# A change to a kernel

A Trainium2 kernel in Tile for eight cores. Each change is traced through the code before it is run; then its result is given, and at the end why.

## The inputs

From the reference program:

~~~python
D_MODEL = 1024
BATCH = 1
SEQ = 256
DEPTH = 2
GRID_W = 64
HEAD_DIM = 64
BRANCH_WIDTH = 512
N_BRANCHES = 4
FOURIER_GROUPS = 8
FOURIER_GROUP_DIM = BRANCH_WIDTH // FOURIER_GROUPS
GQA_Q_HEADS = 8
GQA_KV_HEADS = 2
MLSTM_HEADS = 4
MLSTM_HEAD_DIM = BRANCH_WIDTH // MLSTM_HEADS
MLSTM_CHUNK = 128
DIFF_HEADS = 4
DIFF_QK_DIM = 64
DIFF_V_DIM = 2 * DIFF_QK_DIM
REL_BUCKETS = 32
REL_MAX_DIST = 128
Q_BLOCK = 128
D_FF = 2816
CONV_W = 3
ROPE_BASE = 10000.0
EPS = 1e-6
A_W = BRANCH_WIDTH
B_Q_W = GQA_Q_HEADS * HEAD_DIM
B_KV_W = GQA_KV_HEADS * HEAD_DIM
C_W = BRANCH_WIDTH
C_GATE_W = 4 * MLSTM_HEADS
D_QK_W = DIFF_HEADS * 2 * DIFF_QK_DIM
D_V_W = DIFF_HEADS * DIFF_V_DIM
GATE_W = N_BRANCHES * D_MODEL
SPLIT_WIDTHS = (A_W, B_Q_W, B_KV_W, B_KV_W, C_W, C_W, C_W, C_W, C_GATE_W, D_QK_W, D_QK_W, D_V_W, GATE_W)
IN_WIDTH = A_W + B_Q_W + 2 * B_KV_W + 4 * C_W + C_GATE_W + 2 * D_QK_W + D_V_W + GATE_W
kernel_name = 'hybrid_fourier_gqa_mlstm_diffattn_encoder'
def setup_float32(seed: int = 0) -> dict:
    key = jax.random.key(0)
    ks = jax.random.split(key, 17)
    nrm = lambda k, shape: jax.random.normal(k, shape, F32)
    gate_base = jnp.array([0.0, 3.0, 0.0, 3.0], F32)[None, :, None]
    return {
        'x': nrm(ks[0], (BATCH, SEQ, D_MODEL)),
        'norm_mix_g': 1.0 + 0.02 * nrm(ks[1], (DEPTH, D_MODEL)),
        'w_in': nrm(ks[2], (DEPTH, D_MODEL, IN_WIDTH)) * D_MODEL ** -0.5,
        'mlstm_gate_bias': gate_base + 0.1 * nrm(ks[3], (DEPTH, 4, MLSTM_HEADS)),
        'qk_norm_g': 1.0 + 0.02 * nrm(ks[4], (DEPTH, 2, HEAD_DIM)),
        'mlstm_norm_g': 1.0 + 0.02 * nrm(ks[5], (DEPTH, BRANCH_WIDTH)),
        'diff_lambda': 0.1 * nrm(ks[6], (DEPTH, 4, DIFF_QK_DIM)),
        'diff_norm_g': 1.0 + 0.02 * nrm(ks[7], (DEPTH, DIFF_V_DIM)),
        'rel_bias': 0.5 * nrm(ks[8], (REL_BUCKETS, DIFF_HEADS)),
        'w_branch': nrm(ks[9], (DEPTH, N_BRANCHES, BRANCH_WIDTH, D_MODEL)) * BRANCH_WIDTH ** -0.5,
        'w_out': nrm(ks[10], (DEPTH, D_MODEL, D_MODEL)) * D_MODEL ** -0.5,
        'norm_ffn_g': 1.0 + 0.02 * nrm(ks[11], (DEPTH, D_MODEL)),
        'w_up': nrm(ks[12], (DEPTH, D_MODEL, 2 * D_FF)) * D_MODEL ** -0.5,
        'conv_w': nrm(ks[13], (DEPTH, CONV_W, D_FF)) * CONV_W ** -0.5,
        'conv_b': 0.02 * nrm(ks[14], (DEPTH, D_FF)),
        'w_down': nrm(ks[15], (DEPTH, D_FF, D_MODEL)) * D_FF ** -0.5,
        'final_norm_g': 1.0 + 0.02 * nrm(ks[16], (D_MODEL,)),
    }
def setup_float32(seed=0):
    import zlib
    import numpy as np
    out = dict(_drawn_inputs(seed))
    spreads = {}
    factors = {'qk_norm_g': 8.0,
     'mlstm_norm_g': 6.618,
     'diff_norm_g': 4.496,
     'norm_ffn_g': 2.754,
     'conv_b': 3.888,
     'final_norm_g': 2.871}
    for name, (base, spread) in spreads.items():
        noise = np.random.default_rng([zlib.crc32(name.encode()), seed]).standard_normal(out[name].shape)
        drawn = base * np.exp(spread * noise) if base else spread * noise
        out[name] = __import__('jax').numpy.asarray(drawn.astype(out[name].dtype))
    for name, factor in factors.items():
        out[name] = (out[name] * factor).astype(out[name].dtype)
    return out
def setup_inputs():
    return {k: jnp.asarray(v).astype(jnp.bfloat16) for k, v in setup_float32(0).items()}
~~~

## The kernel

This version passes the check below. Parts that the changes do not touch are left out, as marked.

~~~python
import math
import ml_dtypes
import numpy as np
import concourse.bass as bass
from concourse import mybir
BF = mybir.dt.bfloat16
F32 = mybir.dt.float32
HF = mybir.dt.float16
AF = mybir.ActivationFunctionType
ALU = mybir.AluOpType
AX = mybir.AxisListType
# ... lines 12 to 17 stand in the diff
        "w_branch": (None, None, None, eight),
        "w_out": (None, None, eight),
# ... lines 20 to 23 left out
def _rel_bucket(rel):
# ... lines 25 to 29 left out
        / np.float32(math.log(128 / max_exact)) * np.float32(half - max_exact)
    ).astype(np.int32)
# ... lines 32 to 39 stand in the diff
    ang = 2 * np.pi * np.outer(t, t) / 256.0
    cs, sn = np.cos(ang), np.sin(ang)
# ... lines 42 to 66 left out
        for u, (off, sc) in enumerate([(c * 128, 0.125), (c * 128, 0.125), (0, 1.0), (128, 1.0)]):
# ... lines 68 to 73 left out
    return dict(kb=kb.astype(NB16), kh=kh, hot=hot.astype(NB16))
def kernel(tc, ins, outs):
    nc = tc.nc
    V, S, T, P, D = nc.vector, nc.scalar, nc.tensor, nc.gpsimd, nc.sync
    pid = nc.partition_id()
    vpid = V.partition_id()
    tpid = T.partition_id()
    vc = vpid % 2
# ... lines 82 to 88 left out
    with (
# ... lines 90 to 93 left out
        tc.tile_pool(name="dr", bufs=1, space=bass.MemoryType.DRAM) as dp,
# ... lines 95 to 98 left out
    ):
# ... lines 100 to 103 left out
        X = cp.tile([128, 2, 1024], BF, name="X")
# ... lines 105 to 116 left out
        ones = cp.tile([128, 1], BF, name="ones")
# ... lines 118 to 141 left out
        def load(dst, src, depth=None):
            i = D.dma_start(out=dst, in_=src)
            if depth is not None and len(loads) >= depth:
                tc.add_manual_dep(i.ins, loads[-depth].ins.name,
                                  mybir.DependencyInfo(mybir.DependencyClass.Sync, mybir.DependencyReason.DATA), reason="pace")
            loads.append(i)
        W = [dict() for _ in range(2)]
        def wtile(l, name, shape):
            W[l][name] = wp.tile(shape, BF, name="wu" if name == "wu" else f"{name}{l}")
            return W[l][name]
        def load_cols(dst, l, col, n, depth, split):
            win = ins["w_in"][l].rearrange("(k p) n -> p k n", p=128)
            step = 8 // split
            for k in range(0, 8, step):
                load(dst[:, k:k + step], win[:, k:k + step, bass.ds(col, n)] if not isinstance(col, int) else win[:, k:k + step, col:col + n], depth)
        def load_proj(l, depth, split):
            hh = h * 128
# ... lines 159 to 188 stand in the diff
                load(wo[:, k:k + 4], src[:, k:k + 4], depth)
        def load_ffn(l, depth):
            wu = wtile(l, "wu", [128, 8, 704])
            src = ins["w_up"][l].rearrange("(k p) n -> p k n", p=128)
            for s in range(2):
                for k in range(0, 8, 4):
                    load(wu[:, k:k + 4, s * 352:(s + 1) * 352], src[:, k:k + 4, bass.ds(pid * 352 + s * 2816, 352)], depth)
            wd = wtile(l, "wd", [128, 3, 1024])
# ... lines 197 to 203 stand in the diff
        load_proj(1, 4, 2)
        load_mix(1, 4, 2)
        load_ffn(1, 4)
        def rsq(out_, in_, n):
            P.tensor_tensor(out=out_, in0=in_, in1=mh[:, 0:n], op=ALU.pow)
        mxg = cp.tile([128, 16], F32, name="mxg")
# ... lines 210 to 215 stand in the diff
        hog = cp.tile([128, 2], F32, name="hog")
        dgn = cp.tile([128, 2], F32, name="dgn")
        biasF = cp.tile([128, 256], BF, name="biasF")
        dg = [[[cp.tile([128, 128], BF, name=f"dg{l}{t}{i}") for i in range(3)] for t in range(3)] for l in range(2)]
        lam_init = [0.8 - 0.6 * math.exp(-0.3 * l) for l in range(2)]
        def warm(func):
            j = tp.tile([128, 1], F32, name="warm")
            S.activation(out=j[:], in_=dm[:], func=func)
        def exchange(pay, dst):
            with tc.collective(replica_groups=GROUPS, shared_outs=[dst], sems=1) as cc:
                inc = cc.remote_dma_broadcast_einops(dst, pay, remote_sem=cc.sems[0], repeat="R p f -> S p R f")
                cc.wait_inc(cc.sems[0], inc, acquire=[dst])
        def exchange2(pay, dst, ssq, sdst):
            with tc.collective(replica_groups=GROUPS, shared_outs=[dst, sdst], sems=2) as cc:
                inc = cc.remote_dma_broadcast_einops(dst, pay, remote_sem=cc.sems[0], repeat="R p f -> S p R f")
# ... lines 231 to 249 stand in the diff
                V.tensor_reduce(out=ssq[:], in_=sall[:].rearrange("p r j -> p j r"), axis=AX.X, op=ALU.add)
            ms = ap.tile([128, 2], F32, name="ms")
            V.tensor_scalar(out=ms[:], in0=ssq[:], scalar1=1.0 / 1024, scalar2=EPS, op0=ALU.mult, op1=ALU.add)
# ... lines 253 to 269 stand in the diff
            rsq(ro[:], s2[:], 1)
# ... lines 271 to 286 stand in the diff
            u = st["u"]
            for k in range(8):
                T.matmul(ps, wt[:, k, :], u[:, k, bass.ds(tcc * 128, 128)] if q else u[:, k, :], start=(k == 0), stop=(k == 7))
        def toks(ps, wt, j):
            u = st["u"]
            for k in range(8):
                T.matmul(ps, u[:, k, j * 128:(j + 1) * 128] if j < 2 else u[:, k, bass.ds(tcc * 128, 128)], wt[:, k, :], start=(k == 0), stop=(k == 7))
        def pjt():
            return pj.tile([128, 512], F32, name="j")
# ... lines 296 to 322 stand in the diff
            T.matmul(pcu[:, 0, 1:2], TU, sp[:, 0, 1:2], start=False, stop=True)
# ... lines 324 to 445 stand in the diff
            yield
# ... lines 447 to 510 stand in the diff
            yield
# ... lines 512 to 518 stand in the diff
            py = pb.tile([128, 512], F32, name="b")[:, 0:128]
# ... lines 520 to 533 stand in the diff
            yield
# ... lines 535 to 584 stand in the diff
        T.transpose(ppt, prm[:], ident[0:16, 0:16])
        V.tensor_copy(out=mxg[:], in_=ppt)
        u = ap.tile([128, 8, 256], HF, name="um")
        ssq0 = tp.tile([128, 2], F32, name="ssq0")
        V.memset(ssq0[:], 0.0)
        for g in range(4):
            pt = pj.tile([128, 1024], BF, name="j")[:, 0:512].rearrange("p (a b) -> p a b", a=2)
            for k in range(2):
                kk = g * 2 + k
                for j in range(2):
                    T.transpose(pt[:, k, j * 128:(j + 1) * 128], X[:, j, kk * 128:(kk + 1) * 128], ident)
                if g % 2 == 0 or k == 1:
                    V.tensor_scalar(out=u[:, kk], in0=pt[:, k], scalar1=mxg[:, kk:kk + 1], scalar2=None, op0=ALU.mult)
# ... lines 598 to 602 left out
        V.tensor_copy(out=kf[:, 0:128], in_=kb[:, 0:128])
        V.tensor_copy(out=kf[:, 128:384], in_=kb[:, 768:1024])
        V.memset(ONE, 1.0)
        pt = pc.tile([128, 1024], BF, name="c")[:, 0:256]
        for j in range(2):
            T.transpose(pt[:, j * 128:(j + 1) * 128], X[:, j, bass.ds(tpid * 128, 128)], ident)
        xr = ap.tile([128, 256], F32, name="xr0")
        V.tensor_copy(out=xr[:], in_=pt)
        V.tensor_copy(out=gbf[:].unsqueeze(3), in_=gbias[:].rearrange("p l (g h) -> p l g h", h=4)[:, :, :, bass.ds(vh, 1)])
        warm(AF.Softplus)
        def set_rope(l):
            rg = ropeg[l]
            for u0, gi in ((0, 0), (2, 1)):
                V.tensor_tensor(out=rg[:, u0:u0 + 2, 0, :], in0=rope[:, u0:u0 + 2, 0, :],
                                in1=gb[:, l, gi:gi + 1, :].to_broadcast([128, 2, 64]), op=ALU.mult)
                V.tensor_tensor(out=rg[:, u0:u0 + 2, 1, 0:32], in0=rope[:, u0:u0 + 2, 1, 0:32],
                                in1=gb[:, l, gi:gi + 1, 32:64].to_broadcast([128, 2, 32]), op=ALU.mult)
                V.tensor_tensor(out=rg[:, u0:u0 + 2, 1, 32:64], in0=rope[:, u0:u0 + 2, 1, 32:64],
                                in1=gb[:, l, gi:gi + 1, 0:32].to_broadcast([128, 2, 32]), op=ALU.mult)
# ... lines 622 to 627 stand in the diff
            P.dma_start(out=hbd[:], in_=hbs[:])
            P.dma_start(out=biasF[:], in_=bass.AP(tensor=hbd[:].tensor, offset=hbd[bass.ds(h, 1)].offset, ap=[[1, 128], [1, 256]]))
            yield
            set_rope(0)
# ... lines 632 to 648 stand in the diff
            yield
            ppt = pd.tile([128, 1024], BF, name="d")[:, 0:24]
# ... lines 651 to 653 left out
                V.tensor_copy(out=ccv[0:m, i, :], in_=ppt[0:m, i * 8:(i + 1) * 8])
# ... lines 655 to 660 stand in the diff
                for i in range(3):
# ... lines 662 to 665 left out
        def keep_warm(n):
            ps = pd.tile([128, 512], F32, name="d")
# ... lines 668 to 680 stand in the diff
            warm(AF.Gelu_apprx_tanh)
            MG = ap.tile([128, 8, 256], HF, name="MG")
            exchange(st["acc"][:], MG[:])
            keep_warm(6)
# ... lines 685 to 694 stand in the diff
            _, rc2 = rstd_cols(sall)
            keep_warm(6)
            def up(s, i):
                ps = pjt()[:, 0:256]
                for k in range(8):
# ... lines 700 to 709 stand in the diff
                pcv = pc.tile([128, 512], F32, name="c")[:, 0:256]
# ... lines 711 to 713 left out
                S.activation(out=ge[0:m], in_=pcv[0:m], func=AF.Gelu_apprx_tanh, bias=ccv[0:m, i, 6 + l:7 + l])
                gr = tp.tile([128, 256], F32, name=f"gr{i}")
                V.tensor_tensor(out=gr[0:m], in0=ge[0:m], in1=R2[0:m], op=ALU.mult)
                geR.append(gr)
            def hmul(i):
                V.tensor_tensor(out=hT[0:MM[i], i, :], in0=geR[i][0:MM[i]], in1=lin[i][0:MM[i]], op=ALU.mult)
            lin.append(up(1, 0))
# ... lines 721 to 732 left out
            for i in range(3):
                for g in range(4):
# ... lines 735 to 737 left out
                    if i == 2:
                        if g % 2 == 0:
                            S.copy(out=DP[:, g * 2:g * 2 + 2, :], in_=pds[g])
                        else:
                            V.tensor_copy(out=DP[:, g * 2:g * 2 + 2, :], in_=pds[g])
            DR = ap.tile([128, 8, 256], BF, name="DR")
            with tc.collective(replica_groups=GROUPS, shared_outs=[DR[:]], sems=1) as cc:
                (recv,) = cc.sems
                inc = cc.remote_dma_broadcast_einops(DR[:], DP[:], remote_sem=recv, rearrange="R p S f -> S p R f")
                cc.wait_inc(recv, inc, acquire=[DR[:]])
            keep_warm(6)
            if l == 0:
# ... lines 750 to 759 stand in the diff
                for j in range(2):
                    T.matmul(ps[:, j, :], xr2[:, j * 128:(j + 1) * 128], identf, start=True, stop=False)
                    for k in range(8):
                        T.matmul(ps[:, j, :], DR[:, k, j * 128:(j + 1) * 128], ident, start=False, stop=(k == 7))
                xo = tp.tile([128, 2, 128], BF, name="xo")
                V.tensor_tensor(out=xo[:], in0=ps, in1=gfin[:].unsqueeze(1).to_broadcast([128, 2, 128]), op=ALU.mult)
                sp = tp.tile([128, 2], F32, name="spf")
                jk = tp.tile([128, 2, 128], F32, name="jkf")
                for j in range(2):
                    S.activation(out=jk[:, j, :], in_=ps[:, j, :], func=AF.Square, accum_out=sp[:, j:j + 1])
                FX = ap.tile([128, 8, 256], BF, name="FX")
                sallf = ap.tile([128, 8, 2], F32, name="sallF")
                exchange2(xo[:].rearrange("p a b -> p (a b)"), FX[:], sp[:], sallf[:])
                _, rf = rstd_cols(sallf)
# ... lines 774 to 779 left out
~~~

## The check

Each version is built for the chip and then run in the instruction-level simulator with its race detector on. The run must end, and the outputs must be finite and agree with the reference within bounds. A version can fail by a data race, a semaphore race, a deadlock, NaN or inf, wrong values, a read of memory that it has not written, or a refusal by the build. The simulator fills memory that was never written with NaN and refuses most reads of bytes that still belong to an earlier tile. Tile gives a tile its slot at its first write; tiles of one tag take their slots in the order in which the code first writes them, while other ready work may be reordered; a deadlock over slots is found when the kernel is built.

## Change 1, to the kernel above

~~~diff
--- before.py
+++ after.py
@@ -12,6 +12,7 @@
 GROUPS = [list(range(8))]
 EPS = 1e-6
 NB16 = ml_dtypes.bfloat16
+LOG=[]
 def input_shard_spec():
     eight = ("core_a", "core_b", "hbm")
     return {
@@ -32,8 +33,8 @@
     large = np.minimum(large, half - 1)
     return np.where(rel > 0, half, 0) + np.where(n < max_exact, n, large)
 ORDER = (
-    "r c c c r s c c c s c b b d s c d c d c b b c c d d b a d c b d a b d a b y s s g g g g m m m m",
-    "r c c c r c c c c b b d c d c d c b b c c d d b a d c b d a b d a b y g g g g m m m m",
+    "sssssssssssrrrrqqqqvvvveeccccccccccccccccccccccccccdddddddddddddddddddbbbbbbbbbbbbbbbbbbbbbbbbaaaaaaxggggggggggggymmmmmmmmmmm",
+    "rrrrqqqqvvvveeccccccccccccccccccccccccccdddddddddddddddddddbbbbbbbbbbbbbbbbbbbbbbbbaaaaaaxggggggggggggymmmmmmmmmmm",
 )
 def _tables():
     t = np.arange(256)
@@ -159,30 +160,26 @@
             kv = h // 2 * 64
             wg = wtile(l, "wg16", [128, 8, 16])
             load_cols(wg[:], l, 3328, 16, depth, 1)
-            wC = wtile(l, "wC", [128, 8, 512])
-            wD = wtile(l, "wD", [128, 8, 384])
-            wB = wtile(l, "wB", [128, 8, 256])
-            wA = wtile(l, "wA", [128, 8, 128])
-            def one(w_, i, off):
-                load_cols(w_[:, :, i * 128:(i + 1) * 128], l, hh + off, 128, depth, split)
-            for i, off in enumerate((1792, 1280, 2816)):
-                one(wC, i, off)
-            one(wB, 0, 512)
-            load_cols(wB[:, :, 128:192], l, kv + 1024, 64, depth, 1)
-            load_cols(wB[:, :, 192:256], l, kv + 1152, 64, depth, 1)
-            for i, off in enumerate((3856, 3344)):
-                one(wD, i, off)
-            one(wC, 3, 2304)
-            one(wD, 2, 4368)
-            one(wA, 0, 0)
+            def one(name, off):
+                load_cols(wtile(l, name, [128, 8, 128])[:], l, hh + off, 128, depth, split)
+            one("Ck", 1792)
+            one("Cq", 1280)
+            one("Co", 2816)
+            one("Bq", 512)
+            kvt = wtile(l, "Bkv", [128, 8, 128])
+            load_cols(kvt[:, :, 0:64], l, kv + 1024, 64, depth, 1)
+            load_cols(kvt[:, :, 64:128], l, kv + 1152, 64, depth, 1)
+            one("Dk", 3856)
+            one("Dq", 3344)
+            one("Cv", 2304)
+            one("Dv", 4368)
+            one("A", 0)
         def load_mix(l, depth, split):
-            wg = wtile(l, "wgate", [128, 8, 512])
             for n in GORD:
-                load_cols(wg[:, :, n * 128:(n + 1) * 128], l, pid * 128 + 4880 + n * 1024, 128, depth, split)
-            wb = wtile(l, "wb", [128, 16, 128])
+                load_cols(wtile(l, f"G{n}", [128, 8, 128])[:], l, pid * 128 + 4880 + n * 1024, 128, depth, split)
             src = ins["w_branch"][l].rearrange("n (k p) m -> p (n k) m", p=128)
             for n in GORD:
-                load(wb[:, n * 4:(n + 1) * 4], src[:, n * 4:(n + 1) * 4], depth)
+                load(wtile(l, f"M{n}", [128, 4, 128])[:], src[:, n * 4:(n + 1) * 4], depth)
             wo = wtile(l, "wo", [128, 8, 128])
             src = ins["w_out"][l].rearrange("(k p) m -> p k m", p=128)
             for k in range(0, 8, 4):
@@ -197,7 +194,7 @@
             for i in range(2):
                 load(wd[:, i], ins["w_down"][l, i * 128:(i + 1) * 128], depth)
             load(wd[0:96, 2], ins["w_down"][l, 256:352], depth)
-        GORD = (2, 0, 3, 1)
+        GORD, YORD = (2, 0, 3, 1), (2, 0, 3, 1)
         load_proj(0, None, 1)
         load_mix(0, 4, 2)
         load_ffn(0, 4)
@@ -210,6 +207,7 @@
         prc = cp.tile([128, 20], F32, name="prc")
         ccv = cp.tile([128, 3, 8], F32, name="ccv")
         gown = cp.tile([128, 4], F32, name="gown")
+        ghalf = cp.tile([128, 2], F32, name="ghalf")
         ropeg = [cp.tile([128, 4, 2, 64], F32, name=f"ropeg{l}") for l in range(2)]
         lam = cp.tile([128, 2], F32, name="lam")
         gbf = cp.tile([128, 2, 4], F32, name="gbf")
@@ -231,19 +229,21 @@
                 cc.wait_inc(cc.sems[0], inc, acquire=[dst])
                 inc = cc.remote_dma_broadcast_einops(sdst, ssq, remote_sem=cc.sems[1], repeat="R p f -> S p R f")
                 cc.wait_inc(cc.sems[1], inc, acquire=[sdst])
-        def send_x(xn, g_own, dst, nm):
+        def send_x(ps, c1, g1, base, baseg, dst, xname, nm):
             pay = tp.tile([128, 256], HF, name="pay")
-            V.tensor_scalar(out=pay[:], in0=xn, scalar1=g_own, scalar2=None, op0=ALU.mult)
+            V.scalar_tensor_tensor(out=pay[:], in0=ps, scalar=g1, in1=baseg, op0=ALU.mult, op1=ALU.add)
+            xn = ap.tile([128, 256], F32, name=xname)
+            V.scalar_tensor_tensor(out=xn[:], in0=ps, scalar=c1, in1=base, op0=ALU.mult, op1=ALU.add)
             sq = tp.tile([128, 256], BF, name="sqs")
-            S.activation(out=sq[:], in_=xn, func=AF.Square)
-            ps = pc.tile([128, 512], F32, name="c")[:, 0:2]
-            for j in range(2):
-                T.matmul(ps[:, j:j + 1], sq[:, j * 128:(j + 1) * 128], ones[:, 0:1], start=True, stop=True)
+            S.activation(out=sq[:], in_=xn[:], func=AF.Square)
+            pq = pc.tile([128, 512], F32, name="c")[:, 0:2]
+            for j in range(2):
+                T.matmul(pq[:, j:j + 1], sq[:, j * 128:(j + 1) * 128], ones[:, 0:1], start=True, stop=True)
             sp = tp.tile([128, 2], F32, name="sp")
-            V.tensor_copy(out=sp[:], in_=ps)
+            V.tensor_copy(out=sp[:], in_=pq)
             sall = ap.tile([128, 8, 2], F32, name="sall" + nm)
             exchange2(pay[:], dst[:], sp[:], sall[:])
-            return sall
+            return xn, sall
         def rstd_cols(sall, ssq=None):
             if ssq is None:
                 ssq = tp.tile([128, 2], F32, name="ssq")
@@ -253,17 +253,16 @@
             rc = ap.tile([128, 2], F32, name="rc")
             rsq(rc[:], ms[:], 2)
             return ms, rc
-        def rstd_rows(rc):
+        def rows_mm(rc):
             ps = pc.tile([128, 512], F32, name="c")[:, 0:256]
             for j in range(2):
                 T.matmul(ps[:, j * 128:(j + 1) * 128], rc[:, j:j + 1].to_broadcast([128, 128]), identf, start=True, stop=True)
-            R = ap.tile([128, 256], F32, name="R")
-            S.copy(out=R[:], in_=ps)
-            return R
+            return ps
         def normed(po, ps_of, nm, post):
             junk = tp.tile([128, 128], F32, name=nm + "jk")
             so = tp.tile([128, 1], F32, name=nm + "so")
             S.activation(out=junk[:], in_=po, func=AF.Square, accum_out=so[:])
+            yield
             s2 = tp.tile([128, 1], F32, name=nm + "s2")
             V.tensor_scalar(out=s2[:], in0=so[:], scalar1=1.0 / 128, scalar2=EPS, op0=ALU.mult, op1=ALU.add)
             ro = tp.tile([128, 1], F32, name=nm + "ro")
@@ -271,16 +270,21 @@
             yield
             ob = tp.tile([128, 128], HF, name=nm + "ob")
             S.activation(out=ob[:], in_=po, func=AF.Copy, scale=ro[:])
+            yield
             pt = ps_of()
             T.transpose(pt, ob[:], identh)
+            yield
             post(pt)
-        def softmax_exp(ps, nm):
-            mx = tp.tile([128, 2], F32, name=nm + "mx")
-            pr = tp.tile([128, 2, 256], HF, name=nm + "p")
+            yield
+        def softmax_exp(pss, nm):
+            mx = [tp.tile([128, 1], F32, name=f"{nm}mx{i}") for i in range(2)]
+            pr = [tp.tile([128, 256], HF, name=f"{nm}p{i}") for i in range(2)]
             sm = tp.tile([128, 2], F32, name=nm + "sm")
             for i in range(2):
-                V.tensor_reduce(out=mx[:, i:i + 1], in_=ps[:, i, :], axis=AX.X, op=ALU.max, negate=True)
-                S.activation(out=pr[:, i, :], in_=ps[:, i, :], func=AF.Exp, bias=mx[:, i:i + 1], accum_out=sm[:, i:i + 1])
+                V.tensor_reduce(out=mx[i][:], in_=pss[i], axis=AX.X, op=ALU.max, negate=True)
+                yield
+                S.activation(out=pr[i][:], in_=pss[i], func=AF.Exp, bias=mx[i][:], accum_out=sm[:, i:i + 1])
+                yield
             return pr, sm
         st = {}
         def feat(ps, wt, q):
@@ -296,27 +300,30 @@
         def gen_r(l):
             st["rc_ms"] = rstd_cols(st.get("sall"), st.pop("ssq", None))
             yield
-            st["R"] = rstd_rows(st["rc_ms"][1])
+            ps = rows_mm(st["rc_ms"][1])
+            yield
+            R = ap.tile([128, 256], F32, name="R")
+            S.copy(out=R[:], in_=ps)
+            st["R"] = R
+            yield
+            warm(AF.Exp)
             yield
         def gen_c(l):
-            wC, wg = W[l]["wC"], W[l]["wg16"]
+            w = W[l]
             psg = pc.tile([128, 512], F32, name="c")[:, 0:32].rearrange("p (j g) -> p j g", j=2)
             for j in range(2):
-                toks(psg[:, j, :], wg[:], j)
+                toks(psg[:, j, :], w["wg16"][:], j)
             yield
             ms, rc = st["rc_ms"]
             gs4 = tp.tile([128, 2, 4], F32, name="gs4")
             for j in range(2):
                 V.scalar_tensor_tensor(out=gs4[:, j, :].unsqueeze(2), in0=psg[:, j, :].rearrange("p (g h) -> p g h", h=4)[:, :, bass.ds(vh, 1)],
                                        scalar=rc[:, j:j + 1], in1=gbf[:, l, :].unsqueeze(2), op0=ALU.mult, op1=ALU.add)
+            yield
             gi = gs4[:].rearrange("p j (d t) -> p t d j", t=2)
             sp = tp.tile([128, 2, 2], F32, name="spl")
             S.activation(out=sp[:], in_=gi[:, 1], func=AF.Softplus, scale=-1.0)
             yield
-            psk = pjt()
-            feat(psk[:, 0:256], wC[:, :, 0:128], False)
-            yield
-            warm(AF.Exp)
             pcu = pc.tile([128, 512], F32, name="c")[:, 0:4].rearrange("p (d j) -> p d j", d=2)
             T.matmul(pcu[:, 0, 0:1], TU, sp[:, 0, 0:1], start=True, stop=True)
             T.matmul(pcu[:, 0, 1:2], ONE, sp[:, 0, 0:1], start=True, stop=False)
@@ -324,122 +331,137 @@
             T.matmul(pcu[:, 1, 0:1], TL, sp[:, 1, 0:1], start=True, stop=False)
             T.matmul(pcu[:, 1, 0:1], ONE, sp[:, 1, 1:2], start=False, stop=True)
             T.matmul(pcu[:, 1, 1:2], TL, sp[:, 1, 1:2], start=True, stop=True)
+            yield
             ac = tp.tile([128, 2, 2], F32, name="ac")
             V.tensor_tensor(out=ac[:], in0=gi[:, 0], in1=pcu, op=ALU.add)
             bq = tp.tile([128, 2], F32, name="bq")
             V.tensor_copy(out=bq[:].unsqueeze(2), in_=pcu[:, :, bass.ds(vc, 1)])
             yield
-            psq = pjt()
-            for i in range(2):
-                feat(psq[:, i * 128:(i + 1) * 128], wC[:, :, 128 + i * 128:256 + i * 128], True)
-            yield
-            R = st["R"]
-            KC = tp.tile([128, 256], HF, name="KC")
-            V.scalar_tensor_tensor(out=KC[:], in0=psk[:, 0:256], scalar=128.0 ** -0.5, in1=R[:], op0=ALU.mult, op1=ALU.mult)
-            QO = tp.tile([128, 2, 128], HF, name="QO")
-            V.tensor_tensor(out=QO[:], in0=psq[:, 0:256].rearrange("p (a b) -> p a b", a=2), in1=R[:, bass.ds(vc * 128, 128)].unsqueeze(1).to_broadcast([128, 2, 128]), op=ALU.mult)
-            yield
             psa = pc.tile([128, 512], F32, name="c")[:].rearrange("p (d s) -> p d s", d=2)
             for d in range(2):
                 for j in range(2):
                     T.matmul(psa[:, d, j * 128:(j + 1) * 128], ac[:, d, j:j + 1].to_broadcast([128, 128]), identf, start=True, stop=True)
-            pqk = pc.tile([128, 512], F32, name="c")[:, 0:256]
-            T.matmul(pqk, QO[:, 0, :], KC[:], start=True, stop=True)
+            yield
             am = tp.tile([128, 2, 256], F32, name="am")
             mx_ = tp.tile([128, 2], F32, name="mx_")
             nm = tp.tile([128, 2], F32, name="nm")
-            wgt = tp.tile([128, 2, 256], F32, name="wgt")
             for i in range(2):
                 V.tensor_tensor_reduce(out=am[:, i, :], in0=psa[:, i, :], in1=MASK[:, i, :], scale=1.0, scalar=0.0,
                                        op0=ALU.add, op1=ALU.max, accum_out=mx_[:, i:i + 1])
+            yield
             V.tensor_scalar(out=nm[:], in0=mx_[:], scalar1=-1.0, scalar2=None, op0=ALU.mult)
-            for i in range(2):
-                S.activation(out=wgt[:, i, :], in_=am[:, i, :], func=AF.Exp, bias=nm[:, i:i + 1])
+            yield
+            wgt = [tp.tile([128, 256], F32, name=f"wgt{i}") for i in range(2)]
+            S.activation(out=wgt[0][:], in_=am[:, 0, :], func=AF.Exp, bias=nm[:, 0:1])
+            yield
+            S.activation(out=wgt[1][:], in_=am[:, 1, :], func=AF.Exp, bias=nm[:, 1:2])
+            yield
             fl = tp.tile([128, 2], F32, name="fl")
             V.tensor_tensor(out=fl[:], in0=nm[:], in1=bq[:], op=ALU.add)
+            yield
             fle = tp.tile([128, 2], F32, name="fle")
             S.activation(out=fle[:], in_=fl[:], func=AF.Exp)
             yield
-            psv = pjt()[:, 0:256].rearrange("p (a b) -> p a b", a=2)
-            for j in range(2):
-                toks(psv[:, j, :], wC[:, :, 384:512], j)
-            VC = tp.tile([128, 2, 128], HF, name="VC")
-            for j in range(2):
-                S.activation(out=VC[:, j, :], in_=psv[:, j, :], func=AF.Copy, scale=rc[:, j:j + 1])
-            so_ = tp.tile([128, 128], F32, name="so_")
-            S.activation(out=so_[:], in_=QO[:, 1, :], func=AF.Tanh, scale=0.5)
+            pqk = pc.tile([128, 512], F32, name="c")[:, 0:256]
+            T.matmul(pqk, st["QO"][:, 0, :], st["KC"][:], start=True, stop=True)
             yield
             tf = tp.tile([128, 2, 256], BF, name="tf")
             den = tp.tile([128, 2], F32, name="den")
             for i in range(2):
-                V.tensor_tensor_reduce(out=tf[:, i, :], in0=pqk, in1=wgt[:, i, :], scale=1.0, scalar=0.0,
+                V.tensor_tensor_reduce(out=tf[:, i, :], in0=pqk, in1=wgt[i][:], scale=1.0, scalar=0.0,
                                        op0=ALU.mult, op1=ALU.add, accum_out=den[:, i:i + 1])
+            yield
             dn = tp.tile([128, 2], F32, name="dn")
             V.scalar_tensor_tensor(out=dn[:], in0=den[:], scalar=-1.0, in1=fle[:], op0=ALU.mult, op1=ALU.max)
+            yield
             V.tensor_tensor(out=dn[:], in0=dn[:], in1=den[:], op=ALU.max)
+            yield
             rd = tp.tile([128, 2], F32, name="rd")
             V.reciprocal(out=rd[:], in_=dn[:])
+            yield
             dC = tp.tile([128, 2, 128], BF, name="dC")
             for i in range(2):
                 V.tensor_scalar(out=dC[:, i, :], in0=ident, scalar1=rd[:, i:i + 1], scalar2=None, op0=ALU.mult)
+            yield
+            pw = pc.tile([128, 512], F32, name="c")[:, 0:256]
+            for j in range(2):
+                for i in range(2):
+                    T.matmul(pw[:, j * 128:(j + 1) * 128], tf[:, i, j * 128:(j + 1) * 128], dC[:, i, :], start=(i == 0), stop=(i == 1))
+            yield
+            wT = tp.tile([128, 2, 128], BF, name="cwT")
+            V.tensor_copy(out=wT[:].rearrange("p a b -> p (a b)"), in_=pw)
+            yield
+            po = pc.tile([128, 512], F32, name="c")[:, 0:128]
+            for j in range(2):
+                T.matmul(po, wT[:, j, :], st["VC"][:, j, :], start=(j == 0), stop=(j == 1))
+            yield
+            yield from normed(po, lambda: pc.tile([128, 1024], HF, name="c")[:, 0:128], "c",
+                              lambda pt: V.tensor_tensor(out=st["yo"][2][:], in0=pt, in1=st["OG"][:], op=ALU.mult))
+        def gen_q(l):
+            w = W[l]
+            psk = pjt()
+            feat(psk[:, 0:256], w["Ck"][:], False)
+            yield
+            KC = tp.tile([128, 256], HF, name="KC")
+            V.scalar_tensor_tensor(out=KC[:], in0=psk[:, 0:256], scalar=128.0 ** -0.5, in1=st["R"][:], op0=ALU.mult, op1=ALU.mult)
+            st["KC"] = KC
+            yield
+            psq = pjt()
+            feat(psq[:, 0:128], w["Cq"][:], True)
+            feat(psq[:, 128:256], w["Co"][:], True)
+            yield
+            QO = tp.tile([128, 2, 128], HF, name="QO")
+            V.tensor_tensor(out=QO[:], in0=psq[:, 0:256].rearrange("p (a b) -> p a b", a=2), in1=st["R"][:, bass.ds(vc * 128, 128)].unsqueeze(1).to_broadcast([128, 2, 128]), op=ALU.mult)
+            st["QO"] = QO
+            yield
+        def gen_v(l):
+            w = W[l]
+            psv = pjt()[:, 0:256].rearrange("p (a b) -> p a b", a=2)
+            for j in range(2):
+                toks(psv[:, j, :], w["Cv"][:], j)
+            yield
+            rc = st["rc_ms"][1]
+            VC = tp.tile([128, 2, 128], HF, name="VC")
+            st["VC"] = VC
+            for j in range(2):
+                S.activation(out=VC[:, j, :], in_=psv[:, j, :], func=AF.Copy, scale=rc[:, j:j + 1])
+            yield
+            so_ = tp.tile([128, 128], F32, name="so_")
+            S.activation(out=so_[:], in_=st["QO"][:, 1, :], func=AF.Tanh, scale=0.5)
+            yield
             OG = tp.tile([128, 128], F32, name="OG")
             V.tensor_scalar(out=OG[:], in0=so_[:], scalar1=1.0, scalar2=hog[:, l:l + 1], op0=ALU.add, op1=ALU.mult)
-            yield
-            pw = pc.tile([128, 512], F32, name="c")[:, 0:256]
-            for j in range(2):
-                for i in range(2):
-                    T.matmul(pw[:, j * 128:(j + 1) * 128], tf[:, i, j * 128:(j + 1) * 128], dC[:, i, :], start=(i == 0), stop=(i == 1))
-            wT = tp.tile([128, 2, 128], BF, name="cwT")
-            V.tensor_copy(out=wT[:].rearrange("p a b -> p (a b)"), in_=pw)
-            yield
-            po = pc.tile([128, 512], F32, name="c")[:, 0:128]
-            for j in range(2):
-                T.matmul(po, wT[:, j, :], VC[:, j, :], start=(j == 0), stop=(j == 1))
-            yield from normed(po, lambda: pc.tile([128, 1024], HF, name="c")[:, 0:128], "c",
-                              lambda pt: V.tensor_tensor(out=st["yo"][2][:], in0=pt, in1=OG[:], op=ALU.mult))
+            st["OG"] = OG
             yield
         def gen_y():
             with tc.collective(replica_groups=GROUPS, shared_outs=[y[:] for y in st["Y"]], sems=4) as cc:
-                for i, n in enumerate(GORD):
+                for i, n in enumerate(YORD):
                     inc = cc.remote_dma_broadcast_einops(st["Y"][n][:], st["yo"][n][:], remote_sem=cc.sems[i], repeat="R p f -> S p R f")
                     cc.wait_inc(cc.sems[i], inc, acquire=[st["Y"][n][:]])
             yield
         def gen_d(l):
-            wD = W[l]["wD"]
-            ms, rc = None, None
+            w = W[l]
             psk = pjt()
-            feat(psk[:, 0:256], wD[:, :, 0:128], False)
-            feat(psk[:, 256:384], wD[:, :, 128:256], True)
-            yield
-            ms, rc = st["rc_ms"]
+            feat(psk[:, 0:256], w["Dk"][:], False)
+            yield
+            feat(psk[:, 256:384], w["Dq"][:], True)
+            yield
             R = st["R"]
             KD = tp.tile([128, 256], HF, name="KD")
             V.scalar_tensor_tensor(out=KD[:], in0=psk[:, 0:256], scalar=0.125, in1=R[:], op0=ALU.mult, op1=ALU.mult)
+            yield
             QD = tp.tile([128, 128], HF, name="QD")
             V.tensor_tensor(out=QD[:], in0=psk[:, 256:384], in1=R[:, bass.ds(vc * 128, 128)], op=ALU.mult)
             yield
-            ps = pd.tile([128, 512], F32, name="d")[:].rearrange("p (a b) -> p a b", a=2)
-            ps2 = pjt()[:, 0:256]
-            pss = [ps[:, 0, :], ps2]
+            pss = [pd.tile([128, 512], F32, name="d")[:, 0:256], pjt()[:, 0:256]]
             for m in range(2):
                 T.matmul(pss[m], J, biasF[:], start=True, stop=False)
                 T.matmul(pss[m], QD[m * 64:(m + 1) * 64, :], KD[m * 64:(m + 1) * 64, :], start=False, stop=True)
-            mx = tp.tile([128, 2], F32, name="dmx")
-            pr = tp.tile([128, 2, 256], HF, name="dp")
-            sm = tp.tile([128, 2], F32, name="dsm")
-            for i in range(2):
-                V.tensor_reduce(out=mx[:, i:i + 1], in_=pss[i], axis=AX.X, op=ALU.max, negate=True)
-                S.activation(out=pr[:, i, :], in_=pss[i], func=AF.Exp, bias=mx[:, i:i + 1], accum_out=sm[:, i:i + 1])
-            yield
-            psv = pjt()[:, 0:256].rearrange("p (a b) -> p a b", a=2)
-            for j in range(2):
-                toks(psv[:, j, :], wD[:, :, 256:384], j)
-            VD = tp.tile([128, 2, 128], HF, name="VD")
-            for j in range(2):
-                S.activation(out=VD[:, j, :], in_=psv[:, j, :], func=AF.Copy, scale=rc[:, j:j + 1])
-            yield
+            yield
+            pr, sm = yield from softmax_exp(pss, "d")
             ri = tp.tile([128, 2], F32, name="dri")
             V.reciprocal(out=ri[:], in_=sm[:])
+            yield
             dD = tp.tile([128, 2, 128], HF, name="dD")
             V.tensor_scalar(out=dD[:, 0, :], in0=identh, scalar1=ri[:, 0:1], scalar2=None, op0=ALU.mult)
             V.tensor_scalar(out=dD[:, 1, :], in0=identh, scalar1=ri[:, 1:2], scalar2=lam[:, l:l + 1], op0=ALU.mult, op1=ALU.mult)
@@ -447,64 +469,86 @@
             pw = pd.tile([128, 512], F32, name="d")[:, 0:256]
             for j in range(2):
                 for i in range(2):
-                    T.matmul(pw[:, j * 128:(j + 1) * 128], pr[:, i, j * 128:(j + 1) * 128], dD[:, i, :], start=(i == 0), stop=(i == 1))
+                    T.matmul(pw[:, j * 128:(j + 1) * 128], pr[i][:, j * 128:(j + 1) * 128], dD[:, i, :], start=(i == 0), stop=(i == 1))
+            yield
             wT = tp.tile([128, 2, 128], HF, name="dwT")
             S.copy(out=wT[:].rearrange("p a b -> p (a b)"), in_=pw)
             yield
             po = pd.tile([128, 512], F32, name="d")[:, 0:128]
             for j in range(2):
-                T.matmul(po, wT[:, j, :], VD[:, j, :], start=(j == 0), stop=(j == 1))
+                T.matmul(po, wT[:, j, :], st["VD"][:, j, :], start=(j == 0), stop=(j == 1))
+            yield
             yield from normed(po, lambda: pd.tile([128, 1024], HF, name="d")[:, 0:128], "d",
                               lambda pt: V.tensor_scalar(out=st["yo"][3][:], in0=pt, scalar1=dgn[:, l:l + 1], scalar2=None, op0=ALU.mult))
+        def gen_e(l):
+            psv = pjt()[:, 0:256].rearrange("p (a b) -> p a b", a=2)
+            for j in range(2):
+                toks(psv[:, j, :], W[l]["Dv"][:], j)
+            yield
+            rc = st["rc_ms"][1]
+            VD = tp.tile([128, 2, 128], HF, name="VD")
+            st["VD"] = VD
+            for j in range(2):
+                S.activation(out=VD[:, j, :], in_=psv[:, j, :], func=AF.Copy, scale=rc[:, j:j + 1])
             yield
         def gen_b(l):
-            wB = W[l]["wB"]
+            w = W[l]
             ps = pb.tile([128, 512], F32, name="b")
             qk = ps[:, 0:256].rearrange("p (a b) -> p a b", a=4)
             kv = ps[:, 128:384].rearrange("p (t j b) -> p j t b", t=2, j=2)
-            toks(ps[:, 0:128], wB[:, :, 0:128], 2)
-            for j in range(2):
-                toks(kv[:, j], wB[:, :, 128:256], j)
+            toks(ps[:, 0:128], w["Bq"][:], 2)
+            yield
+            for j in range(2):
+                toks(kv[:, j], w["Bkv"][:], j)
+            yield
+            sq = tp.tile([128, 4, 64], F32, name="sq")
+            S.activation(out=sq[:], in_=qk, func=AF.Square)
             yield
             ms, rc = st["rc_ms"]
             em = tp.tile([128, 4], F32, name="em")
             V.tensor_scalar(out=em[:, 0:2], in0=ms[:, bass.ds(vc, 1)].to_broadcast([128, 2]), scalar1=EPS, scalar2=None, op0=ALU.mult)
             V.tensor_scalar(out=em[:, 2:4], in0=ms[:], scalar1=EPS, scalar2=None, op0=ALU.mult)
-            sq = tp.tile([128, 4, 64], F32, name="sq")
-            S.activation(out=sq[:], in_=qk, func=AF.Square)
+            yield
             rg = ropeg[l]
             ss = tp.tile([128, 4], F32, name="ss")
             V.tensor_reduce(out=ss[:], in_=sq[:], axis=AX.X, op=ALU.add)
+            yield
             s2 = tp.tile([128, 4], F32, name="ss2")
             V.scalar_tensor_tensor(out=s2[:], in0=ss[:], scalar=1.0 / 64, in1=em[:], op0=ALU.mult, op1=ALU.add)
             rs = tp.tile([128, 4], F32, name="rs")
             rsq(rs[:], s2[:], 4)
+            yield
             ra = tp.tile([128, 4, 64], F32, name="ra")
             V.tensor_tensor(out=ra[:], in0=qk, in1=rg[:, :, 0, :], op=ALU.mult)
+            yield
             rb2 = tp.tile([128, 4, 64], F32, name="rb2")
             V.tensor_tensor(out=rb2[:, :, 0:32], in0=qk[:, :, 32:64], in1=rg[:, :, 1, 0:32], op=ALU.mult)
             V.tensor_tensor(out=rb2[:, :, 32:64], in0=qk[:, :, 0:32], in1=rg[:, :, 1, 32:64], op=ALU.mult)
+            yield
             VB = tp.tile([128, 2, 64], HF, name="VB")
             for j in range(2):
                 S.activation(out=VB[:, j, :], in_=ps[:, 256 + j * 64:320 + j * 64], func=AF.Copy, scale=rc[:, j:j + 1])
             yield
             V.tensor_tensor(out=ra[:], in0=ra[:], in1=rb2[:], op=ALU.add)
+            yield
             qkb = tp.tile([128, 4, 64], HF, name="qkb")
             V.tensor_tensor(out=qkb[:], in0=ra[:], in1=rs[:].unsqueeze(2).to_broadcast([128, 4, 64]), op=ALU.mult)
             yield
             pt = pb.tile([64, 1024], HF, name="b")[:, 0:512].rearrange("p (a b) -> p a b", a=4)
             for i in range(4):
                 T.transpose(pt[:, i, :], qkb[:, i, :], identh)
+            yield
             qkT = tp.tile([64, 4, 128], HF, name="qkT")
             V.tensor_copy(out=qkT[:], in_=pt)
             yield
-            pss = pb.tile([128, 512], F32, name="b")[:].rearrange("p (a b) -> p a b", a=2)
-            for i in range(2):
-                T.matmul(pss[:, i, :], qkT[:, i, :], qkT[:, 2:4, :], start=True, stop=True)
-            pr, sm = softmax_exp(pss, "b")
-            yield
+            pss = [pb.tile([128, 512], F32, name="b")[:, 0:256], pjt()[:, 0:256]]
+            for i in range(2):
+                T.matmul(pss[i], qkT[:, i, :], qkT[:, 2:4, :], start=True, stop=True)
+            yield
+            pr, sm = yield from softmax_exp(pss, "b")
             ri = tp.tile([128, 2], F32, name="bri")
             V.reciprocal(out=ri[:], in_=sm[:])
+            yield
             dB = tp.tile([128, 2, 128], HF, name="dB")
             for i in range(2):
                 V.tensor_scalar(out=dB[:, i, :], in0=identh, scalar1=ri[:, i:i + 1], scalar2=None, op0=ALU.mult)
@@ -512,7 +556,8 @@
             pw = pb.tile([128, 512], F32, name="b")
             for i in range(2):
                 for j in range(2):
-                    T.matmul(pw[:, (i * 2 + j) * 128:(i * 2 + j + 1) * 128], pr[:, i, j * 128:(j + 1) * 128], dB[:, i, :], start=True, stop=True)
+                    T.matmul(pw[:, (i * 2 + j) * 128:(i * 2 + j + 1) * 128], pr[i][:, j * 128:(j + 1) * 128], dB[:, i, :], start=True, stop=True)
+            yield
             pT = tp.tile([128, 4, 128], HF, name="pT")
             S.copy(out=pT[:].rearrange("p a b -> p (a b)"), in_=pw[:])
             yield
@@ -520,14 +565,15 @@
             for i in range(2):
                 for j in range(2):
                     T.matmul(py[i * 64:(i + 1) * 64, :], VB[:, j, :], pT[:, i * 2 + j, :], start=(j == 0), stop=(j == 1))
+            yield
             S.copy(out=st["yo"][1][:], in_=py)
             yield
         def gen_a(l):
-            wA = W[l]["wA"]
             ps = pjt()[:, 0:256].rearrange("p (a b) -> p a b", a=2)
             for j in range(2):
-                toks(ps[:, j, :], wA[:], j)
-            ms, rc = st["rc_ms"]
+                toks(ps[:, j, :], W[l]["A"][:], j)
+            yield
+            rc = st["rc_ms"][1]
             A_ = tp.tile([128, 2, 128], HF, name="A_")
             for j in range(2):
                 S.activation(out=A_[:, j, :], in_=ps[:, j, :], func=AF.Copy, scale=rc[:, j:j + 1])
@@ -535,50 +581,54 @@
             ps = pjt()[:, 0:256]
             for j in range(2):
                 T.matmul(ps, A_[:, j, :], CS[:, j, :], start=(j == 0), stop=(j == 1))
+            yield
             p1 = tp.tile([128, 256], HF, name="p1")
             S.copy(out=p1[:], in_=ps)
             yield
             ps = pjt()[:, 0:128]
             T.matmul(ps, CD, p1[:, 0:128], start=True, stop=False)
             T.matmul(ps, SD, p1[:, 128:256], start=False, stop=True)
+            yield
             S.copy(out=st["yo"][0][:], in_=ps)
             yield
         def gen_g(l):
-            wg = W[l]["wgate"]
-            th = ap.tile([128, 4, 256], HF, name="th")
-            st["th"] = th
+            st["th"] = [ap.tile([128, 256], HF, name=f"th{n}") for n in range(4)]
             for n in GORD:
                 ps = pjt()[:, 0:256]
-                feat(ps, wg[:, :, n * 128:(n + 1) * 128], False)
+                feat(ps, W[l][f"G{n}"][:], False)
+                yield
                 gs = tp.tile([128, 256], F32, name="gs", bufs=2)
                 V.tensor_tensor(out=gs[:], in0=ps, in1=st["R"][:], op=ALU.mult)
-                S.activation(out=th[:, n, :], in_=gs[:], func=AF.Tanh, scale=0.5)
                 yield
+                S.activation(out=st["th"][n][:], in_=gs[:], func=AF.Tanh, scale=0.5)
+                yield
+        def gen_x(l):
+            xg = tp.tile([128, 256], F32, name="xg")
+            V.tensor_scalar(out=xg[:], in0=st["xr"][:], scalar1=gown[:, 2 + l:3 + l], scalar2=None, op0=ALU.mult)
+            st["xg"] = xg
+            yield
         def gen_m(l):
-            wb = W[l]["wb"]
             acc = None
-            for q, n in enumerate(GORD):
+            for q, n in enumerate(YORD):
                 ps = pjt()[:, 0:256]
                 for k in range(4):
-                    T.matmul(ps, wb[:, n * 4 + k, :], st["Y"][n][:, 2 * k:2 * k + 2, :], start=(k == 0), stop=(k == 3))
+                    T.matmul(ps, W[l][f"M{n}"][:, k, :], st["Y"][n][:, 2 * k:2 * k + 2, :], start=(k == 0), stop=(k == 3))
+                yield
                 pr_ = tp.tile([128, 256], F32, name="gbp", bufs=2)
-                V.scalar_tensor_tensor(out=pr_[:], in0=st["th"][:, n, :], scalar=1.0, in1=ps, op0=ALU.add, op1=ALU.mult)
+                V.scalar_tensor_tensor(out=pr_[:], in0=st["th"][n][:], scalar=1.0, in1=ps, op0=ALU.add, op1=ALU.mult)
+                yield
                 if acc is None:
                     acc = pr_
                 else:
                     nacc = tp.tile([128, 256], HF if q == 3 else F32, name="mgb" if q == 3 else "acc", bufs=2)
                     V.tensor_tensor(out=nacc[:], in0=acc[:], in1=pr_[:], op=ALU.add)
                     acc = nacc
-                st["acc"] = acc
-                yield
+                    st["acc"] = acc
+                    yield
         def run(order, **gens):
             g = dict(gens)
-            for k in order.split():
-                if k in g:
-                    next(g[k], None)
-            for k, x in g.items():
-                for _ in x:
-                    pass
+            for k in order:
+                n0=len(nc.cur_bb.bb.instructions); next(g[k]); ii=list(nc.cur_bb.bb.instructions); LOG.append((order is ORDER[1],k,[(i.name,str(i.engine),type(i).__name__) for i in ii[n0:]]))
         ctx = tc.manual_schedule(engines={ET.PE, ET.Activation, ET.DVE})
         ctx.__enter__()
         ppt = pc.tile([128, 1024], BF, name="c")[:, 0:16]
@@ -622,6 +672,7 @@
         def gen_setup():
             hb = pd.tile([128, 512], F32, name="d")[0:4, 0:384]
             T.matmul(hb, rb[:], hot[:], start=True, stop=True)
+            yield
             hbs = tp.tile([4, 384], BF, name="hbs")
             V.tensor_copy(out=hbs[:], in_=hb)
             hbd = dp.tile([4, 384], BF, name="hbd")
@@ -632,17 +683,21 @@
             yield
             ppt = pd.tile([128, 1024], BF, name="d")[:, 0:20]
             T.transpose(ppt, prx[:], ident[0:20, 0:20])
+            yield
             V.tensor_copy(out=prc[:], in_=ppt)
             V.tensor_scalar(out=hog[:], in0=prc[:, 16:18], scalar1=0.5, scalar2=None, op0=ALU.mult)
             for l in range(2):
                 V.tensor_scalar(out=dgn[:, l:l + 1], in0=prc[:, 18 + l:19 + l], scalar1=1.0 - lam_init[l], scalar2=None, op0=ALU.mult)
+            yield
             lamp = tp.tile([128, 4, 64], F32, name="lamp")
             lv = lamt[:].rearrange("p l (a b) d -> p (l a) b d", b=2)
             V.tensor_tensor(out=lamp[:], in0=lv[:, :, 0, :], in1=lv[:, :, 1, :], op=ALU.mult)
             lams = tp.tile([128, 4], F32, name="lams")
             V.tensor_reduce(out=lams[:], in_=lamp[:], axis=AX.X, op=ALU.add)
+            yield
             lame = tp.tile([128, 4], F32, name="lame")
             S.activation(out=lame[:], in_=lams[:], func=AF.Exp)
+            yield
             for l in range(2):
                 V.scalar_tensor_tensor(out=lam[:, l:l + 1], in0=lame[:, 2 * l + 1:2 * l + 2], scalar=-lam_init[l],
                                        in1=lame[:, 2 * l:2 * l + 1], op0=ALU.add, op1=ALU.subtract)
@@ -655,6 +710,8 @@
             for i in range(2):
                 V.tensor_copy(out=gown[:, i:i + 1], in_=mxg[:, bass.ds(vpid + i * 8, 1)])
                 V.tensor_copy(out=gown[:, 2 + i:3 + i], in_=prc[:, bass.ds(vpid + i * 8, 1)])
+            V.tensor_scalar(out=ghalf[:], in0=gown[:, 2:4], scalar1=0.5, scalar2=None, op0=ALU.mult)
+            yield
             set_rope(1)
             yield
             for l in range(2):
@@ -668,13 +725,15 @@
             for _ in range(n):
                 T.matmul(ps[:], ident, kb[:, 256:768], start=True, stop=True)
         st["ssq"] = ssq0
+        st["xr"] = xr
         for l in range(2):
             w = W[l]
             L = str(l)
             st["u"] = u
             st["Y"] = [ap.tile([128, 8, 128], HF, name=f"Y{n}") for n in range(4)]
             st["yo"] = [ap.tile([128, 128], HF, name=f"yo{n}") for n in range(4)]
-            gens = dict(r=gen_r(l), c=gen_c(l), d=gen_d(l), b=gen_b(l), a=gen_a(l), g=gen_g(l), m=gen_m(l), y=gen_y())
+            gens = dict(r=gen_r(l), c=gen_c(l), q=gen_q(l), v=gen_v(l), d=gen_d(l), e=gen_e(l), b=gen_b(l), a=gen_a(l),
+                        g=gen_g(l), x=gen_x(l), m=gen_m(l), y=gen_y())
             if l == 0:
                 gens["s"] = gen_setup()
             run(ORDER[l], **gens)
@@ -685,10 +744,8 @@
             ps = pjt()[:, 0:256]
             for k in range(8):
                 T.matmul(ps, w["wo"][:, k, :], MG[:, k, :], start=(k == 0), stop=(k == 7))
-            xr2 = ap.tile([128, 256], F32, name="xr2" + L)
-            V.scalar_tensor_tensor(out=xr2[:], in0=ps, scalar=0.5, in1=xr[:], op0=ALU.mult, op1=ALU.add)
             v = ap.tile([128, 8, 256], HF, name="vf")
-            sall = send_x(xr2[:], gown[:, 2 + l:3 + l], v, "f")
+            xr2, sall = send_x(ps, 0.5, ghalf[:, l:l + 1], st["xr"][:], st["xg"][:], v, "xr2" + L, "f")
             wu, wd = w["wu"], w["wd"]
             MM = [128, 128, 96]
             hT = ap.tile([128, 3, 256], BF, name="hT")
@@ -700,10 +757,15 @@
                     T.matmul(ps[0:MM[i]], wu[:, k, s * 352 + i * 128:s * 352 + i * 128 + MM[i]], v[:, k, :], start=(k == 0), stop=(k == 7))
                 return ps
             pa_ = [up(0, 0), up(0, 1)]
-            R2 = rstd_rows(rc2)
+            psr = rows_mm(rc2)
+            R2 = ap.tile([128, 256], F32, name="R")
+            S.copy(out=R2[:], in_=psr)
             pa_.append(up(0, 2))
             for i in range(3):
                 V.tensor_tensor(out=AL[i][0:MM[i], 2:258], in0=pa_[i][0:MM[i]], in1=R2[0:MM[i]], op=ALU.mult)
+            if l == 0:
+                xg2 = tp.tile([128, 256], F32, name="xg")
+                V.tensor_scalar(out=xg2[:], in0=xr2[:], scalar1=gown[:, 1:2], scalar2=None, op0=ALU.mult)
             geR, lin = [], []
             def conv(i):
                 m = MM[i]
@@ -750,10 +812,8 @@
                 ps = pjt()[:, 0:256]
                 for k in range(8):
                     T.matmul(ps, ident, DR[:, k, :], start=(k == 0), stop=(k == 7))
-                xr = ap.tile([128, 256], F32, name="xr1")
-                V.tensor_tensor(out=xr[:], in0=ps, in1=xr2[:], op=ALU.add)
                 u = ap.tile([128, 8, 256], HF, name="um")
-                st["sall"] = send_x(xr[:], gown[:, 1:2], u, "m")
+                st["xr"], st["sall"] = send_x(ps, 1.0, gown[:, 1:2], xr2[:], xg2[:], u, "xr1", "m")
                 keep_warm(6)
             else:
                 ps = pjt()[:, 0:256].rearrange("p (a b) -> p a b", a=2)
~~~

### Trace

1. Hunks in order.
- `LOG=[]` is added. `ORDER` becomes one character per step, with no spaces.
- `load_proj`/`load_mix`: `wC`, `wD`, `wB`, `wA`, `wgate` and `wb` split into ten, four and four weight tiles. `YORD` is added.
- New `ghalf` [128,2]. `send_x` now forms `pay` and `xn` itself from PSUM. `rstd_rows` becomes `rows_mm`.
- `normed` and `softmax_exp` gain yields. `softmax_exp` returns lists.
- `gen_c` loses its projections to `gen_q`/`gen_v`; `gen_d` loses V to `gen_e`. `gen_r`, `gen_b`, `gen_a`, `gen_g` and `gen_m` gain yields. `gen_x` is new.
- `run` drops the default of `next` and the drain loop, and appends to `LOG`.
- `gen_setup` gains yields and writes `ghalf`. The layer loop uses `st["xr"]`, `xg` and `xg2`.

2. Does each letter count equal its generator's yields? One letter too many raises StopIteration; one too few drops work, since the drain is gone.
- r: after `rstd_cols`, `rows_mm`, the copy and `warm`, 4; string `rrrr`.
- q: psk, KC, psq, QO, 4. v: psv, VC, so_, OG, 4. e: 2. All match.
- c: psg, gs4, sp, pcu, bq, psa, am, nm, wgt0, wgt1, fl, fle, pqk, den, dn, second dn, rd, dC, pw, wT, po make 21. `normed` has 5 (so, rsq, ob, transpose, post), total 26. The run of c reads as 26.
- d: 5 up to pss, 4 in `softmax_exp`, then ri, dD, pw, wT, po, and 5: total 19, against 19.

3. Remaining letters.
- b: 14 up to pss (toks, kv, sq, em, ss, rs, ra, rb2, VB, add, qkb, pt, qkT, pss), 4, then ri, dB, pw, pT, py, yo: 24, against 24.
- a: 6. x: 1. y: 1. g: 4 trips of 3, 12, against 12.
- m: the first trip has 2 (acc is None), the other three have 3 each: 11, against 11.
- s: added yields follow hb, the transpose, dgn, lams, lame and ghalf, 6. Printed old ones follow biasF, `set_rope(0)`, lam and `set_rope(1)`, 4. The tail after `for i in range(3):` is left out. The old order carried five s, consistent with a fifth yield there, giving 11 against `sssssssssss`. The second string has no s, and `gens["s"]` exists only for l == 0.

4. Is anything read before it is written under the new serial order? s runs first, so `biasF`, `hog`, `lam`, `dgn`, `ropeg[0]`, `gown` and `ghalf` precede d, v, b and x. `st["R"]` is set in r's third step, before q. `gen_v` reads `st["QO"]`, set by q's fourth step. `gen_c` reads `st["KC"]`, `st["QO"]`, `st["VC"]` and, through the lambda, `st["OG"]`; q and v stand before c. `st["VD"]` is set in e before d. `st["th"]` is set in g before m, and `st["yo"]` is written by a, b, c and d before y. All present.

5. Weight tiles. The old `wC` offsets were 1792, 1280, 2816 and 2304 for k, q, o and v; the new `Ck`, `Cq`, `Co`, `Cv` use the same. `Dk` 3856, `Dq` 3344 and `Dv` 4368 match the old slices. `Bkv` columns 0:64 and 64:128 are both loaded before `toks(kv[:, j], w["Bkv"][:], j)`. `M{n}` takes `src[:, n*4:(n+1)*4]` and is read as `[:, k, :]`, k 0..3. Bytes per layer: old 8192+6144+4096+2048 = 20480, new 10 × 2048 = 20480. Gates are 4 × 2048 = 8192 and branches 4 × 1024 = 4096, both unchanged.

6. Does `send_x` compute the same values? Layer mix: `pay = ps*ghalf + xg`, where ghalf = 0.5·gown[2+l] and xg = xr·gown[2+l]; this equals (0.5·ps + xr)·g. The end of layer 0 uses `1.0, gown[:, 1:2], xr2[:], xg2[:]`, with xg2 = xr2·gown[1]; this equals (ps + xr2)·g. Each has one PSUM tensor, one SBUF tensor and a [P,1] or immediate scalar, within the Trainium skill's PSUM limit of one PSUM tensor input for VectorE. `pay` is written to SBUF as half. The final branch still uses `xr2`, now the returned tile.

7. Could tag `xg` jam or be overwritten? x of layer 0 writes it, `send_x` reads it, then `xg2` is written on the same manually ordered VectorE stream, read in the second `send_x`, and only then does layer 1's x write. One slot would suffice. `xr0` is last read in layer 0's `send_x`; `xr1` is written later.

8. Are PSUM slots sufficient? Each phase runs to its end. In c, pcu is last read by bq before psa's first write; psa by am before pqk; po by `ob` before pt. In b, `ps` is last read by VB and rb2, before pt. b's and d's scores hold one pb or pd tile plus one pj tile, and psk is consumed before that. The three live `pjt` tiles of `pa_` are as many as before, with `psr` in pc. No tile waits on a release written after it.

9. PSUM accumulation. `psk[:, 256:384]` starts after the 0:256 group stopped; the skill's PSUM page says `first_mm` clears bits and not data, so finished sums stay. b's Bq group and the two kv groups run in sequence on disjoint columns. pcu's groups close before the next starts. Splitting the score pair over two banks removes sharing. Engine crossings over one tile are ordered by the generated semaphores.

10. Accumulators and lists: `pr[i][:]` and `sm[:, i:i + 1]` are both written before ri and pw. `wgt[i][:]` [128,256] fits pqk. In `gen_m`, `st["acc"]` is set only after q ≥ 1; at q = 3 it is the half tile `mgb` that `exchange` needs. `gbp` with bufs=2 holds q0 and q1, which are consumed before q2's write is stuck.

11. Collectives: gen_y keeps four sends and four semaphores, with `YORD` equal to `GORD`, identical on all cores. `exchange2` is untouched. g comes before y in program order, as u's readers do before the next write to u.

12. Does `run` itself emit anything? It reads `nc.cur_bb.bb.instructions` and appends strings to `LOG`. It emits no instruction; whether those attributes exist is not shown. `warm(AF.Exp)` moved into r changes only table loads, which are placed before any function that needs them.

13. Weighing: no race, missing writer or arithmetic change appears. The riskiest new dependence is the exact step count without a drain; the counts of steps 2 and 3 close it, except for the unprinted tail of `gen_setup`, supported by the old five s. The riskiest new access is `xg` in `send_x`, closed by `st["xg"] = xg` from x before m. The forecast is that the version, slow but fully ordered, will pass.

Verdict before the run: it passes the check (chance of passing: 86 in 100).

### Result

The version passed the check.

## Why change 1 passed

A near version read memory that it had not written, or went out of bounds:

~~~text
concourse.bass_interp.WorkerFailure: Worker process crashed during simulation: 6 (exit code 1), 8 (exit code 1)
Worker 6 raised RuntimeError: Attempt to read data for sbuf tensor yo2_381 (id: 111) accessed memory that's uninitialized
(The other workers' errors are in this exception's `raised`, and on stderr.)
~~~

From that version to this one:

~~~diff
--- before.py
+++ after.py
@@ -34,6 +34,6 @@
     return np.where(rel > 0, half, 0) + np.where(n < max_exact, n, large)
 ORDER = (
-    "sssssssssssrrrrqqqqvvvveecccccccccccccccccccccccccdddddddddddddddddddddbbbbbbbbbbbbbbbbbbbbbbbbaaaaaaxggggggggggggymmmmmmmmmmm",
-    "rrrrqqqqvvvveecccccccccccccccccccccccccdddddddddddddddddddddbbbbbbbbbbbbbbbbbbbbbbbbaaaaaaxggggggggggggymmmmmmmmmmm",
+    "sssssssssssrrrrqqqqvvvveeccccccccccccccccccccccccccdddddddddddddddddddbbbbbbbbbbbbbbbbbbbbbbbbaaaaaaxggggggggggggymmmmmmmmmmm",
+    "rrrrqqqqvvvveeccccccccccccccccccccccccccdddddddddddddddddddbbbbbbbbbbbbbbbbbbbbbbbbaaaaaaxggggggggggggymmmmmmmmmmm",
 )
 def _tables():
@@ -624,12 +624,10 @@
                     V.tensor_tensor(out=nacc[:], in0=acc[:], in1=pr_[:], op=ALU.add)
                     acc = nacc
+                    st["acc"] = acc
                     yield
-                st["acc"] = acc
         def run(order, **gens):
             g = dict(gens)
             for k in order:
-                try: n0=len(nc.cur_bb.bb.instructions); next(g[k]); LOG.append((k,n0,len(nc.cur_bb.bb.instructions)))
-                except StopIteration: print('STOP',k)
-            for k in g: print(k, sum(1 for _ in g[k]))
+                n0=len(nc.cur_bb.bb.instructions); next(g[k]); ii=list(nc.cur_bb.bb.instructions); LOG.append((order is ORDER[1],k,[(i.name,str(i.engine),type(i).__name__) for i in ii[n0:]]))
         ctx = tc.manual_schedule(engines={ET.PE, ET.Activation, ET.DVE})
         ctx.__enter__()
~~~

Without the old drain loop, `run` does only `next(g[k])` per letter. So each letter must appear exactly as often as its generator yields. The tightest place is the last step of `gen_c`. It yields 21 times up to `po`, and `normed` adds 5. The write of `st["yo"][2]`, made by `post(pt)`, therefore happens in the 26th step, and both strings give c 26 letters and d 19.

The near version had one c fewer (25) in each string, and more letters d than the 19 yields of `gen_d`. Each surplus d only hit `except StopIteration`. The c step holding `post` was left to the closing `for k in g: print(k, sum(1 for _ in g[k]))`, after y. `gen_y` therefore sent `st["yo"][2][:]` before any write, which is the message's uninitialised `yo2_381`.

The rule that reading unwritten memory fails comes from the check and the message; the step counts come from the code.

Removing that drain also needed `st["acc"] = acc` before the `yield`. After it, the 11th m step would stop with the q = 2 sum in `st["acc"]`. That variant was not run.

On a chip. No chip run of this version is shown, and a pass in the simulator leaves that open.

The trace in hindsight. The forecast was right. Steps 2 and 3 decided it. Recounted: r 4, q 4, v 4, e 2, c 26, d 19, b 24, a 6, x 1, g 12, y 1, m 11. Step 3 rests on a left-out tail for s: six added and four printed yields need one more, inferred from the old five s. The pass is consistent with 11 and settles that none of the letters overran. It also settles step 12's doubt whether `nc.cur_bb.bb.instructions` exists.

To carry over. When a generator schedule loses its drain loop, count each generator's yields, nested `yield from` included, against its letters, and check that the last write before a consumer, such as `yo` before `y` or `st["acc"]`, falls inside a counted step.
